# Transformer block with sparse attention, cross attention and an expert layer

A Trainium2 kernel in raw Bass, and a series of changes to it. Each change is traced through the code, then its result is given.

SP streams weight slots through a ring of four places in `ring_raw`. ACT copies each slot into `ring_hi`, DVE writes the remainder into `ring_lo`, and PE multiplies the halves with split activations into PSUM banks. `landed`, `hi_ready`, `lo_ready` and `slots_done` count each slot through these steps; SP refills a place after `lo_ready`, and `high` overwrites `ring_hi` after `slots_done` shows that the previous slot's matmuls have ended. Two weight pairs, slots 8 and 9 and slots 18 and 19, feed `compress`, which compresses blocks of keys and values. Attention units, residual norms, cross attention and a gathered expert layer follow, ordered by further semaphores, and SP stores the result.

## The inputs

The reference program's inputs, by name, type and shape:

~~~text
x: float32 [1, 256, 2048]
mem: float32 [1, 256, 2048]
w_in: float32 [1, 2048, 5656]
cmp_pe_k: float32 [1, 32, 128]
cmp_w1_k: float32 [1, 32, 128, 128]
cmp_w2_k: float32 [1, 128, 128]
cmp_pe_v: float32 [1, 32, 128]
cmp_w1_v: float32 [1, 32, 128, 128]
cmp_w2_v: float32 [1, 128, 128]
w_out: float32 [1, 2048, 2048]
ln1_g: float32 [1, 2048]
ln1_b: float32 [1, 2048]
xa_wq: float32 [1, 2048, 512]
xa_wkv: float32 [1, 2048, 1024]
xa_wo: float32 [1, 512, 2048]
ln2_g: float32 [1, 2048]
ln2_b: float32 [1, 2048]
peer_wq: float32 [1, 2048, 2048]
peer_subkeys: float32 [1, 8, 2, 128, 128]
peer_u: float32 [1, 16384, 2048]
peer_v: float32 [1, 16384, 2048]
ln3_g: float32 [1, 2048]
ln3_b: float32 [1, 2048]
~~~

## The kernel

This version passes the check below. Parts that the changes do not touch are left out, as marked.

~~~python
from contextlib import ExitStack
import concourse.bass as bass
from concourse import mybir
F32 = mybir.dt.float32
F32R = mybir.dt.float32r
U32 = mybir.dt.uint32
ALU = mybir.AluOpType
ACT = mybir.ActivationFunctionType
AX_X = mybir.AxisListType.X
P = 128
T = 256
TT = T // P
D = 2048
KO = D // P
NQ = D // 512
HD = 128
NSA_H, MOBA_H, GROUPS = 8, 8, 2
CMP_STRIDE, CMP_LEN = 16, 32
N_CMP = T // CMP_STRIDE - 1
XA_H = 4
PEER_H, NKEYS, TOPK = 8, 128, 16
SCALE = float(HD) ** -0.5
ALPHA = 2.0 ** 0.25
EPS = 1e-5
MASKED = -1.0e30
TAKEN = -3.0e38
SLOPES = [2.0 ** (-(i + 1) / 2.0) for i in range(16)]
S_KC = 0
S_W1K = 8
S_NQ = 10
S_W1V = 18
S_GATE = 20
S_V = 21
S_MQK = 33
S_WOUT = 49
S_XK = 65
S_XV = 69
S_XQ = 73
S_XO = 77
S_PQ = 81
EARLY_G = 5
S_U0 = 97
S_V0 = S_U0 + 8 * EARLY_G
S_PEER = S_V0 + 8 * EARLY_G
GROUPS_P = 16
LATE_G = GROUPS_P - EARLY_G
PER_G = 16
N_SLOTS = S_PEER + LATE_G * PER_G
N_EARLY = 8 * EARLY_G
R = 4
AHEAD = R - 1
RP = 8
RV = 4
RH = 3
ND = 192
NS = T - ND
PAIRS = PEER_H * TOPK
GATHERS = PAIRS * NS // P
BUFS = 3
N_NQ, N_GATE, N_MQK, N_XK, N_XQ, N_PQ, N_U = 8, 16, 17, 33, 37, 41, 57
B_KS, B_KW, B_NQ, B_MQ = 0, 2, 4, 12
A_X = 4
A_MIX = A_X + 4
A_MEM = A_MIX + 4
A_H1 = A_MEM + 8
A_XO = A_H1 + XA_H
A_H2 = A_XO + 8
UNITS = 24
DEEP = 3
QUAD = 4
STAGE_T = 16
SQ = STAGE_T // QUAD
N_STAGE = ND // STAGE_T
QUADS = ND // QUAD
WHILE_LOADING = 4
CHOICE_S = 8 * EARLY_G - QUADS // 4 - WHILE_LOADING
GELU_G = 8
IN_G, IN_LOADING, IN_V0, IN_LATE = 6, 2, 16, 10
IN_LATE_U = 7
class Steps:
    def __init__(self, eng, sem):
        self.eng, self.sem, self.n = eng, sem, 0
    def done(self, ins):
        ins.then_inc(self.sem, 1)
        self.n += 1
    def settle(self):
        self.eng.wait_ge(self.sem, self.n)
def build(nc, a):
    with ExitStack() as ctx:
        def sb(name, shape, dt=F32, c=ctx):
            return c.enter_context(nc.sbuf_tensor(name, shape, dt))
        def sem(name):
            return ctx.enter_context(nc.semaphore(name))
        bank = [ctx.enter_context(nc.psum_tensor(f"bank{i}", [P, 512], F32)) for i in range(8)]
# ... lines 95 to 100 left out
        with ExitStack() as c0:
            sb("below_split", [P, RV, 2048], c=c0)
            split_a = sb("split_a", [P, RH - 1, 2, 2048], F32R, c0)
            late_raw = sb("late_raw", [P, RP - RV, 2048], c=c0)
            gb3 = sb("gb3", [P, 2, D], c=c0)
        experts = sb("experts", [P, RP, 2048])
        early = sb("early", [P, 32, T])
        rows = sb("rows", [P, BUFS, D])
        hrow = sb("hrow", [P, D])
        ident = sb("ident", [P, P])
        stats = sb("stats", [P, TT, NQ, 6])
        mv2 = sb("mv2", [P, TT, 2])
        rstd = sb("rstd", [P, TT])
        with ExitStack() as c0:
            act_raw = sb("act_raw", [P, KO, T], c=c0)
        with ExitStack() as c0:
            CW = T + 16
            cmpT = sb("cmpT", [P, 4, CW], F32, c0)
            blocks_hl = sb("blocks_hl", [P, CMP_LEN, 2, 32], F32R, c0)
            hidT = sb("hidT", [P, 2, 32], F32, c0)
            hpart = sb("hpart", [P, 2, 32], F32, c0)
            pe_raw = sb("pe_raw", [P, 2, CMP_LEN], F32, c0)
            w2 = sb("w2", [P, 2, P], F32, c0)
        with ExitStack() as c0:
            heads = sb("heads", [P, KO, T], c=c0)
        hres = sb("hres", [P, TT, D])
        with ExitStack() as c1:
            qkT = sb("qkT", [P, 28, T], c=c1)
            vN = sb("vN", [P, TT, 1536], c=c1)
            dist = sb("dist", [P, 384], c=c1)
            distc = sb("distc", [P, TT, NSA_H, 16], c=c1)
            maskc = sb("maskc", [P, TT, NSA_H, 16], c=c1)
            pT = sb("pT", [P, 2, 384], c=c1)
# ... lines 134 to 197 left out
        SQUARES = [P, PEER_H, TOPK, TOPK]
        def early_chunk(k):
            flat = early[:].rearrange("p c t -> p (c t)")
            return flat[:, k * ND:(k + 1) * ND]
        def raw_slot(n):
            if n < N_EARLY:
                return experts[:, n % RP, :], x_part[n % RP], n // RP + 1
            if n < 2 * N_EARLY:
                m = n - N_EARLY
                return experts[:, m % RV, :], x_part[m % RV], N_EARLY // RP + m // RV + 1
            k = n - 2 * N_EARLY
            if k % RP < RV:
                return experts[:, k % RP, :], x_part[k % RP], N_EARLY // RP + N_EARLY // RV + k // RP + 1
            return late_raw[:, k % RP - RV, :], late_part[k % RP - RV], k // RP + 1
        def v_slot(m):
            return N_EARLY + m if m < N_EARLY else 2 * N_EARLY + PER_G * ((m - N_EARLY) // 8) + 8 + (m - N_EARLY) % 8
        def v_split(m):
            slot = split_b[:] if m % RH == 0 else split_a[:, m % RH - 1]
            return slot[:, 0, :], slot[:, 1, :]
        cand = pq[:, 0:8, :].rearrange("p h (i j) -> p h i j", i=TOPK)
        hot = pq[:, 8:16, :].rearrange("p h (i j) -> p h i j", i=TOPK)
        landed = [sem(f"landed{r}") for r in range(R)]
        hi_ready = sem("hi_ready")
        lo_ready = sem("lo_ready")
        slots_done = sem("slots_done")
        tb_out = sem("tb_out")
        blocks_ready = sem("blocks_ready")
        blocks_hi = sem("blocks_hi")
        blocks_lo = sem("blocks_lo")
        hid_part = sem("hid_part")
        hid_sum = sem("hid_sum")
        gate_psum = sem("gate_psum")
        act_nb = sem("act_nb")
        dve_nb = sem("dve_nb")
        x_landed = [sem(f"x_landed{i}") for i in range(4)]
        const_landed = sem("const_landed")
        mem_landed = sem("mem_landed")
        res_landed = sem("res_landed")
        gb_landed = sem("gb_landed")
        subk_landed = sem("subk_landed")
        act_hi = sem("act_hi")
        act_lo = sem("act_lo")
        pool_step = sem("pool_step")
# ... lines 241 to 307 left out
        eidx_landed = sem("eidx_landed")
        gpair_landed = sem("gpair_landed")
        row_landed = [sem(f"row_landed{i}") for i in range(BUFS)]
        row_used = sem("row_used")
        wpair_gelu = sem("wpair_gelu")
        wpair_ready = sem("wpair_ready")
        back_ready = sem("back_ready")
        stored = sem("stored")
        gdram = nc.dram_tensor("gate_matrix", (P, N_STAGE, P, STAGE_T), F32, kind="Internal").ap()
        block = ctx.enter_context(nc.Block())
        @block.sync
        def _(sp):
            for s in range(R):
                k = slice(4 * s, 4 * s + 4)
                sp.dma_start(act_raw[:, k, :], a["xT"][:, k, :]).then_inc(x_landed[s], 16)
                sp.dma_start(ring_raw[:, s, :], a["stream"][s]).then_inc(landed[s], 16)
            rounds = (S_U0 - R) // R
            with sp.Fori(0, rounds) as i:
                for r in range(R):
                    sp.wait_ge(lo_ready, i * R + (r + 1))
                    sp.dma_start(ring_raw[:, r, :], a["stream"][i * R + (R + r)]).then_inc(landed[r], 16)
            for s in range(R + rounds * R, S_U0):
                sp.wait_ge(lo_ready, s - R + 1)
                sp.dma_start(ring_raw[:, s % R, :], a["stream"][s]).then_inc(landed[s % R], 16)
            sp.wait_ge(lo_ready, S_U0)
            for x in range(RP):
                if x == R:
                    sp.wait_ge(slots_done, S_U0)
                sp.dma_start(experts[:, x, :], a["stream"][S_U0 + x]).then_inc(x_part[x], 16)
            for n in range(RP, N_SLOTS - S_U0):
                m, k = n - N_EARLY, n - 2 * N_EARLY
                if m < RV:
                    sp.wait_ge(u_done, n - RP + 1 if m < 0 else N_EARLY - RP + RV * (RP // RV - 2) + m + 1)
                elif k < RV:
                    sp.wait_ge(v_lo, m - RV + 1)
                elif k < RP:
                    sp.wait_ge(wt_ready, N_EARLY)
                else:
                    g, i = (k - RP) // PER_G, (k - RP) % PER_G
                    if i < 8:
                        sp.wait_ge(u_done, N_EARLY + 8 * g + i + 1)
                    else:
                        sp.wait_ge(v_lo, N_EARLY + 8 * g + i - 8 + 1)
                tile, landing, _ = raw_slot(n)
                sp.dma_start(tile, a["stream"][S_U0 + n]).then_inc(landing, 16)
            for j in range(NQ):
                sp.wait_ge(ln_ready, 16 + 2 * (j + 1))
                cols = slice(j * 512, (j + 1) * 512)
                sp.dma_start(a["out"].rearrange("(t p) d -> p t d", p=P)[:, :, cols], hres[:, :, cols]).then_inc(stored, 16)
            sp.wait_ge(stored, 16 * NQ)
        @block.gpsimd
        def _(pool):
# ... lines 360 to 396 left out
            pool.dma_start(subk[:], a["subkT"]).then_inc(subk_landed, 16)
            pool.iota(iota_row[:], [[1, P]], base=0, channel_multiplier=0, allow_small_or_imprecise_dtypes=True).then_inc(consts, 1)
            pool.wait_ge(slots_done, S_U0)
            for half in range(2):
                pool.dma_start(hrow[half * NS:(half + 1) * NS, :], hres[NS:P, 1, :]).then_inc(hrow_landed, 16)
# ... lines 402 to 422 left out
        def _(pe):
            PASSES = ((0, 0), (0, 1), (1, 0))
            ring = (ring_hi, ring_lo)
            act = (actT_hi, actT_lo)
            def block_slot(s, n, lap=None, fresh=None, tiles=(0, KO)):
                if tiles[0] == 0:
                    pe.wait_ge(lo_ready, s + 1 if lap is None else lap + (s + 1))
                for k in range(*tiles):
                    if fresh and k % 4 == 0:
                        pe.wait_ge(act_lo, fresh[k // 4])
                    for i, (w, x) in enumerate(PASSES):
                        last = pe.matmul(bank[n % 2][:, 0:T], ring[w][:, s % R, k * P:(k + 1) * P], act[x][:, k, :],
                                         start=(k == 0 and i == 0), stop=(k == KO - 1 and i == 2))
                if tiles[1] == KO:
                    last.then_inc(slots_done, 1)
            def row_slot(s, q, nq, outs, fresh=None):
                r = s % R
                pe.wait_ge(lo_ready, s + 1)
                if fresh:
                    pe.wait_ge(act_lo, fresh)
                for t in range(TT):
                    for j in range(4):
                        k = 4 * q + j
                        for n, (x, w) in enumerate(PASSES):
                            last = pe.matmul(outs[t][:, :], act[x][:, k, t * P:(t + 1) * P],
                                             ring[w][:, r, j * 512:(j + 1) * 512],
                                             start=(q == 0 and j == 0 and n == 0),
                                             stop=(q == nq - 1 and j == 3 and n == 2))
                last.then_inc(slots_done, 1)
            def pair(m):
                return bank[2 + 2 * (m % 2)], bank[3 + 2 * (m % 2)]
            for n in range(8):
                if n >= 2:
                    pe.wait_ge(tb_out, n - 1)
                block_slot(S_KC + n, n, fresh=(1, 2, 3, 4) if n == 0 else None)
            def compress(kv):
                out = bank[6 + kv]
                pe.wait_ge(blocks_lo, kv + 1)
                for half in range(2):
                    s = (S_W1K, S_W1V)[kv] + half
                    pe.wait_ge(lo_ready, s + 1)
                    for j in range(16):
                        l = 16 * half + j
                        w = [ring[i][:, s % R, j * P:(j + 1) * P] for i in range(2)]
                        pe.matmul(out[:, 0:64], w[0], blocks_hl[:, l].rearrange("p c n -> p (c n)"), start=(l == 0),
                                  stop=(l == CMP_LEN - 1), skip_group_check=True)
                        last = pe.matmul(out[:, 0:32], w[1], blocks_hl[:, l, 0, :], start=False, stop=(l == CMP_LEN - 1),
                                         skip_group_check=True)
                    last.then_inc(slots_done, 1)
            compress(0)
            for b in range(NSA_H):
                pe.wait_ge(tb_out, N_NQ + b - 1)
                block_slot(S_NQ + b, N_NQ + b)
            pe.wait_ge(const_landed, 32)
            pe.wait_ge(hid_ready, 1)
            pe.matmul(bank[6][:, 128:160], w2[:, 0, :], hidT[:, 0, :], start=True, stop=True).then_inc(kc_psum, 1)
            compress(1)
            pe.wait_ge(tb_out, N_GATE - 1)
            block_slot(S_GATE, N_GATE)
            for q in range(4):
                row_slot(S_V + q, q, 4, pair(0))
            pe.wait_ge(tb_out, N_GATE + 1)
            pe.wait_ge(hid_ready, 2)
            for t in range(TT):
                last = pe.transpose(bank[7][:, t * P:(t + 1) * P], gateT[:, t * P:(t + 1) * P], ident[:])
# ... lines 488 to 513 left out
            def scores(u):
                qb, kb, _, _ = units[u]
                out = bank[4 + u % 2]
                pe.matmul(out[:, 0:P], qkT[:, qb, 0:P], qkT[:, kb, 0:P], start=True, stop=True)
                pe.matmul(out[:, P:384], qkT[:, qb, P:T], qkT[:, kb, :], start=True, stop=True).then_inc(s_ready, 1)
            def turn(u):
                pe.wait_ge(p_ready, 2 * (u + 1))
                if u >= 2:
                    pe.wait_ge(pt_out, u - 1)
                for i in range(3):
                    last = pe.transpose(bank[6 + u % 2][:, i * P:(i + 1) * P], z[:, u % DEEP, i * P:(i + 1) * P], ident[:])
                last.then_inc(pt_done, 1)
            def weigh(u):
# ... lines 527 to 538 left out
                pe.matmul(out[:, P:T], vN[:, 1, vcol:vcol + P], pT[:, u % 2, T:384], start=False, stop=True,
                          skip_group_check=True).then_inc(pv_done, 1)
            done = 0
            def moba_blocks(upto):
                nonlocal done
                while done < min(upto, 2 * MOBA_H):
                    pe.wait_ge(tb_out, N_MQK + done - 1)
                    block_slot(S_MQK + done, N_MQK + done)
                    done += 1
# ... lines 548 to 576 left out
            def turn_residual(kq, banks, ready):
                pe.wait_ge(ln_ready, ready)
                for t in range(TT):
                    for i in range(4):
                        k = 4 * kq + i
                        last = pe.transpose(bank[banks[t]][:, i * P:(i + 1) * P], hres[:, t, k * P:(k + 1) * P], ident[:])
                    last.then_inc(ht_done, 1)
# ... lines 584 to 639 left out
            def early_slot(k, tiles=(0, KO)):
                if tiles[0] == 0:
                    pe.wait_ge(tb_out, N_U + k - 1)
                    pe.wait_ge(x_part[k % RP], 16 * (k // RP + 1))
                for ko in range(*tiles):
                    last = pe.matmul(bank[(N_U + k) % 2][:, 0:ND], experts[:, k % RP, ko * P:(ko + 1) * P], h2T[:, ko, :],
                                     start=(ko == 0), stop=(ko == KO - 1))
                if tiles[1] == KO:
                    last.then_inc(u_done, 1)
# ... lines 649 to 668 left out
            def split_products(c, hi, lo, banks, first, final):
                both, small = banks
                pe.matmul(both[:, :], w_split[:, c, 0:P], hi, start=first, stop=False, skip_group_check=True)
                pe.matmul(both[:, :], w_split[:, c, 2 * P:3 * P], hi, start=False, stop=False, skip_group_check=True)
                pe.matmul(small[:, :], w_split[:, c, P:2 * P], hi, start=first, stop=False, skip_group_check=True)
                pe.matmul(both[:, :], w_split[:, c, 0:P], lo, start=False, stop=final, skip_group_check=True)
                return pe.matmul(small[0:ND - P, :], w_split[:, c, P:ND], lo, start=False, stop=final, skip_group_check=True)
# ... lines 676 to 691 left out
            def folded(j):
                pe.wait_ge(v_out, 4 + 2 * (NQ * (LATE_G - 1) + j + 1))
                if j >= 2:
                    pe.wait_ge(dve_nb, 16 + j - 1)
                cols = slice(j * 512, (j + 1) * 512)
                pe.matmul(bank[6 + j % 2][:, :], fold[:, 0:P], accC[:, cols], start=True, stop=False)
                pe.matmul(bank[6 + j % 2][:, :], fold[:, NS:NS + P], hrow[:, cols], start=False, stop=True).then_inc(back_ready, 1)
            for g in range(LATE_G):
                for i in range(8):
# ... lines 701 to 714 left out
                for j in range(NQ):
                    pe.wait_ge(v_out, 4 + max(0, 2 * (NQ * g + j - 1)))
                    for half in range(2):
# ... lines 718 to 720 left out
                        for c4 in range(4):
                            c = 4 * half + c4
                            if j == 0:
                                pe.wait_ge(w_ready, N_EARLY + 8 * g + c + 1)
                            cols = slice(c4 * 512, (c4 + 1) * 512)
                            last = split_products(c, hi[:, cols], lo[:, cols], pair(j), c == 0, c == 7)
                        last.then_inc(v_used, 1)
                    if g == LATE_G - 1 and j:
                        if j == 1:
                            pe.wait_ge(row_used, 2 * GATHERS)
                        folded(j - 1)
            folded(NQ - 1)
        @block.scalar
        def _(act):
            st = Steps(act, act_step)
            def high(s, lap=None):
                r, laps = s % R, 16 * (s // R + 1)
                act.wait_ge(landed[r], laps if lap is None else lap * (16 // R) + laps)
                if lap is not None:
                    act.wait_ge(slots_done, lap + (s - AHEAD))
                elif s >= R:
                    act.wait_ge(slots_done, s - AHEAD)
                act.copy(ring_hi[:, r, :], ring_raw[:, r, :]).then_inc(hi_ready, 1)
            def deviation(n):
                act.wait_ge(var_ready, n)
                act.activation(rstd[:], rstd[:], ACT.Sqrt).then_inc(rstd_ready, 1)
            def rows_out(s, m, dst):
                act.wait_ge(slots_done, s + 1)
                for t in range(TT):
                    act.copy(dst(t), bank[2 + 2 * (m % 2) + t][:, :]).then_inc(act_nb, 1)
            def block_out(s, n, dst, scale=None, lap=None):
                act.wait_ge(slots_done, s + 1 if lap is None else lap + (s + 1))
                if scale is None:
                    ins = act.copy(dst, bank[n % 2][:, 0:T])
                else:
                    ins = act.mul(dst, bank[n % 2][:, 0:T], scale)
                ins.then_inc(tb_out, 1)
            for k in range(4):
                q = slice(4 * k, 4 * k + 4)
                act.wait_ge(x_landed[k], 16)
                act.copy(actT_hi[:, q, :], act_raw[:, q, :]).then_inc(act_hi, 1)
                if k < AHEAD:
                    high(k)
            for n in range(8):
                high(n + AHEAD)
                if n == 0:
                    act.wait_ge(act_lo, A_X)
                block_out(n, n, cmpT[:, n, 0:T] if n < 4 else qkT[:, n - 4, :])
            def blocks_high(kv):
                act.wait_ge(blocks_ready, kv + 1)
                act.copy(blocks_hl[:, :, 0, :], blocks[:]).then_inc(blocks_hi, 1)
            def hidden(kv):
                act.wait_ge(slots_done, (S_W1K, S_W1V)[kv] + 2)
                act.copy(hpart[:, kv, :], bank[6 + kv][:, 32:64]).then_inc(hid_part, 1)
                act.wait_ge(hid_sum, kv + 1)
                act.activation(hidT[:, kv, :], hpart[:, kv, :], ACT.Gelu_apprx_tanh).then_inc(hid_ready, 1)
            blocks_high(0)
            for s in range(S_W1K, S_NQ):
                high(s + AHEAD)
            hidden(0)
            blocks_high(1)
            for b in range(NSA_H):
                high(S_NQ + b + AHEAD)
                block_out(S_NQ + b, N_NQ + b, qkT[:, B_NQ + b, :], SCALE)
            act.wait_ge(kc_psum, 1)
            act.copy(kcT[:], bank[6][:, 128:160]).then_inc(kc_ready, 1)
            for s in range(S_W1V, S_GATE):
                high(s + AHEAD)
            hidden(1)
            high(S_GATE + AHEAD)
            block_out(S_GATE, N_GATE, gateT[:])
            for s in range(S_V, S_MQK):
                high(s + AHEAD)
# ... lines 794 to 804 left out
            for b in range(2):
                act.wait_ge(vc_psum, b + 1)
                act.copy(vcm[:, 4 * b:4 * b + 4, :].rearrange("p h d -> p (h d)"), bank[4 + b][:, :]).then_inc(vc_ready, 1)
            act.wait_ge(pct_psum, 1)
            act.copy(pcT[:], bank[7][:, 0:T]).then_inc(pct_ready, 1)
            units = causal_units()
            def exponentials(u):
                act.wait_ge(nm_ready, u + 1)
                for t, (c0, c1) in enumerate(((0, P), (P, 384))):
                    act.activation(z[:, u % DEEP, c0:c1], z[:, u % DEEP, c0:c1], ACT.Exp, bias=nm[:, u % DEEP, t:t + 1],
                                   accum_out=rs[:, u % DEEP, t:t + 1]).then_inc(e_done, 1)
            def turned_out(u):
                act.wait_ge(pt_done, u + 1)
                if u >= 2:
                    act.wait_ge(pv_done, u - 1)
                act.copy(pT[:, u % 2, :], bank[6 + u % 2][:, 0:384]).then_inc(pt_out, 1)
            def out_of_bank(u):
                h, i, kind = units[u][2], u // 3, u % 3
                if kind:
                    act.wait_ge(pv_done, u + 1)
                    act.copy(heads[:, h, :], bank[3 if kind == 2 else 2][:, 0:T]).then_inc(head_out, 1)
            done = 0
            def moba_blocks(upto):
                nonlocal done
                while done < min(upto, 2 * MOBA_H):
                    high(S_MQK + done + AHEAD)
                    block_out(S_MQK + done, N_MQK + done, qkT[:, B_MQ + done, :], SCALE if done % 2 == 0 else None)
                    done += 1
            moba_blocks(2)
            exponentials(0)
            for u in range(UNITS + 2):
# ... lines 836 to 841 left out
                if u < UNITS:
                    moba_blocks(3 + (2 * u + 2) // 3)
            act.wait_ge(slots_done, S_WOUT)
            for k in range(4):
                q = slice(4 * k, 4 * k + 4)
                act.wait_ge(head_out, 16)
                act.copy(actT_hi[:, q, :], heads[:, q, :]).then_inc(act_hi, 1)
            for s in range(S_WOUT, S_XK):
                high(s + AHEAD)
                if s >= S_XK - 4:
                    k = s - (S_XK - 4)
                    q = slice(4 * k, 4 * k + 4)
                    act.wait_ge(mem_landed, 16)
                    act.wait_ge(slots_done, s + 1)
                    act.copy(actT_hi[:, q, :], mem_raw[:, q, :]).then_inc(act_hi, 1)
            high(S_XK + AHEAD)
            deviation(1)
# ... lines 859 to 862 left out
            def residual_high(kq, first):
                for t in range(TT):
                    act.wait_ge(ht_done, first + 2 * kq + t + 1)
                    act.copy(actT_hi[:, 4 * kq:4 * kq + 4, t * P:(t + 1) * P],
                             bank[HT_BANKS[kq % 2][t]][:].rearrange("p (k t) -> p k t", k=4)).then_inc(act_hi, 1)
            for q in range(4):
                high(S_XV + q + AHEAD)
                act.wait_ge(slots_done, S_XV + q + 1)
                residual_high(q, 0)
            rows_out(S_XV + 3, 7, lambda t: xv[:, t, :])
# ... lines 873 to 880 left out
            for h in range(XA_H):
                act.wait_ge(xt_done, h + 1)
                if h >= 2:
                    act.wait_ge(xo_done, h - 1)
                act.copy(xpT[:, h % 2, :], bank[6 + h % 2][:, :]).then_inc(xt_out, 1)
                act.wait_ge(xo_done, h + 1)
                act.copy(actT_hi[:, h, :], bank[h % 2][:, 0:T]).then_inc(act_hi, 1)
            for j in range(NQ):
                high(S_XO + j + AHEAD)
            deviation(2)
            act.wait_ge(slots_done, S_PQ)
            for q in range(4):
                for t, n in ((0, P), (1, ND - P)):
                    act.wait_ge(ht_done, 8 + 2 * q + t + 1)
                    turned = bank[HT_BANKS[q % 2][t]][:].rearrange("p (k t) -> p k t", k=4)
                    act.copy(actT_hi[:, 4 * q:4 * q + 4, t * P:(t + 1) * P], turned).then_inc(act_hi, 1)
                    act.copy(h2T[:, 4 * q:4 * q + 4, t * P:t * P + n], turned[:, :, 0:n]).then_inc(h2_ready, 1)
            for b in range(16):
                if b + AHEAD < 16:
# ... lines 900 to 902 left out
            for i in range(4):
                act.copy(sc[:, 4 * i:4 * i + 4, :].rearrange("p b k -> p (b k)"), bank[i][:, :]).then_inc(key_out, 1)
            def early_activation(k):
                act.wait_ge(u_done, k + 1)
                act.activation(early_chunk(k), bank[(N_U + k) % 2][:, 0:ND], ACT.Gelu_apprx_tanh).then_inc(tb_out, 1)
            for k in range(CHOICE_S):
                early_activation(k)
# ... lines 910 to 931 left out
            def load_gates(q):
                if q >= 2:
                    act.wait_ge(wt_ready, 4 * (q - 1))
                act.dma_start(gbuf[:, q % 2], gdram[:, :, 4 * q:4 * q + 4, :]).then_inc(g_landed[q % 2], 16)
            def v_high(m):
                tile, landing, count = raw_slot(v_slot(m))
                act.wait_ge(landing, 16 * count)
                if m >= RH:
                    act.wait_ge(v_used, m - RH + 1)
                elif m:
                    act.wait_ge(u_done, N_EARLY - 4 + 2 * m)
                act.copy(v_split(m)[0], tile).then_inc(v_hi, 1)
            def w_high(c):
                act.wait_ge(wt_ready, c + 1)
                if c >= 8:
                    act.wait_ge(v_used, c - 7 if c < N_EARLY else c - c % 8)
                act.copy(w_split[:, c % 8, 0:ND], wt[:, c % 2, :]).then_inc(w_hi, 1)
                if c % 4 == 3 and c // 4 + 2 < 4 * 8:
                    load_gates(c // 4 + 2)
# ... lines 951 to 967 left out
            for n, j in enumerate(V0_LAST):
                if n < NQ - 1:
                    act.wait_ge(v_bank, n + 1)
                else:
                    act.wait_ge(v_used, N_EARLY)
                act.copy(accC[:, j * 512:(j + 1) * 512], bank[V0_BANKS[j][1]][:, :]).then_inc(c_out, 1)
            for g in range(EARLY_G, GROUPS_P):
                for i in range(8):
                    c = 8 * g + i
                    act.wait_ge(u_done, c + 1)
                    act.wait_ge(wt_ready, c - 1)
                    act.activation(ga[:, i % 2, :], bank[(N_U + i) % 2][:, 0:ND], ACT.Gelu_apprx_tanh).then_inc(tb_out, 1)
                    if i:
                        w_high(c - 1)
# ... lines 982 to 985 left out
                    if i + RH < 8:
                        v_high(8 * g + i + RH)
                if g == GELU_G:
                    act.wait_ge(row_used, GATHERS)
                    act.activation(wpair[:], apair[:], ACT.Gelu_apprx_tanh).then_inc(wpair_gelu, 1)
            deviation(3)
        @block.vector
        def _(dve):
            st = Steps(dve, dve_step)
            def low(s, lap=None):
                r = s % R
                dve.wait_ge(hi_ready, s + 1 if lap is None else lap + (s + 1))
                dve.tensor_tensor(ring_lo[:, r, :], ring_raw[:, r, :], ring_hi[:, r, :].bitcast(F32),
                                  ALU.subtract).then_inc(lo_ready, 1)
            def part(ap, src):
                return dve.tensor_tensor(ap[1], src, ap[0].bitcast(F32), ALU.subtract)
            for k in range(4):
                q = slice(4 * k, 4 * k + 4)
                dve.wait_ge(act_hi, k + 1)
                part((actT_hi[:, q, :], actT_lo[:, q, :]), act_raw[:, q, :]).then_inc(act_lo, 1)
                if k < AHEAD:
                    low(k)
            dve.wait_ge(act_lo, A_X)
            st.done(dve.memset(cmpT[:, :, T:], 0.0))
            for s in range(4):
                low(s + AHEAD)
            def blocks_sum(kv):
                dve.wait_ge(const_landed, 32)
                for g in range(GROUPS):
                    src = cmpT[:, 2 * kv + g, 0:CW]
                    windows = bass.AP(src.tensor, src.offset, [src.ap[0], [1, CMP_LEN], [CMP_STRIDE, 16]])
                    ins = dve.tensor_tensor(blocks[:, :, 16 * g:16 * g + 16], windows,
                                            pe_raw[:, kv, :].unsqueeze(2).broadcast_to([P, CMP_LEN, 16]), ALU.add)
                    st.done(ins)
                st.settle()
                dve.sem_inc(blocks_ready, 1)
            def blocks_low(kv):
                dve.wait_ge(blocks_hi, kv + 1)
                part((blocks_hl[:, :, 0, :], blocks_hl[:, :, 1, :]), blocks[:]).then_inc(blocks_lo, 1)
            def hidden_sum(kv):
                dve.wait_ge(hid_part, kv + 1)
                dve.tensor_tensor(hpart[:, kv, :], hpart[:, kv, :], bank[6 + kv][:, 0:32], ALU.add).then_inc(hid_sum, 1)
            dve.wait_ge(tb_out, 4)
            st.settle()
            blocks_sum(0)
            for s in range(4, S_W1K):
                low(s + AHEAD)
            blocks_low(0)
            for s in range(S_W1K, S_NQ):
                low(s + AHEAD)
            hidden_sum(0)
            blocks_sum(1)
            blocks_low(1)
            for s in range(S_NQ, S_GATE):
                low(s + AHEAD)
                if s == S_NQ:
                    dve.wait_ge(blocks_lo, 2)
                    st.done(dve.memset(hid_m[:], 0.0))
            hidden_sum(1)
            dve.wait_ge(hid_ready, 2)
            st.settle()
            for h in range(NSA_H):
                g = h // (NSA_H // GROUPS)
                ins = dve.tensor_copy(hid_m[:, h, 16 * h:16 * h + N_CMP], hidT[:, 1, 16 * g:16 * g + N_CMP])
            ins.then_inc(hidm_ready, 1)
            for s in range(S_GATE, S_V + 5):
                low(s + AHEAD)
            dve.wait_ge(gate_exp, 1)
            gflat = gates[:].rearrange("p t h b -> p (t h b)")
            st.done(dve.tensor_scalar(gflat, gflat, 1.0, None, ALU.add))
            st.settle()
            st.done(dve.reciprocal(gflat, gflat))
            dve.wait_ge(sc_psum, 1)
# ... lines 1059 to 1086 left out
            def biased(u):
                h = units[u][2]
                slope = SLOPES[2 * h] if h < NSA_H else SLOPES[2 * (h - NSA_H) + 1]
                dve.wait_ge(s_ready, u + 1)
                if u >= DEEP:
                    dve.wait_ge(pt_done, u - DEEP + 1)
                dve.scalar_tensor_tensor(out=z[:, u % DEEP, :], in0=dist[:], scalar=slope, in1=bank[4 + u % 2][:, 0:384],
                                         op0=ALU.mult, op1=ALU.add).then_inc(z_done, 1)
                dve.wait_ge(z_done, u + 1)
                for t, (c0, c1) in enumerate(((0, P), (P, 384))):
                    ins = dve.tensor_reduce(nm[:, u % DEEP, t:t + 1], z[:, u % DEEP, c0:c1], AX_X, ALU.max, negate=True)
                ins.then_inc(nm_ready, 1)
            def normed(u):
                h = units[u][2]
                dve.wait_ge(e_done, 2 * (u + 1))
                if u >= DEEP:
                    dve.wait_ge(p_ready, 2 * (u - DEEP + 1))
                ins = dve.reciprocal(rr[:, u % DEEP, :], rs[:, u % DEEP, :])
                if h < NSA_H:
                    st.done(ins)
                    st.settle()
                    ins = dve.tensor_tensor(rr[:, u % DEEP, :], rr[:, u % DEEP, :], gates[:, :, h, 1 + u % 3], ALU.mult)
                ins.then_inc(r_ready, 1)
            done = 0
            def moba_blocks(upto):
                nonlocal done
                while done < min(upto, 2 * MOBA_H):
                    low(S_MQK + done + AHEAD)
                    done += 1
# ... lines 1116 to 1125 left out
            def add_rows(s, bank0, j, scale, nb, stat):
                for t in range(TT):
                    h = hres[:, t, j * 512:(j + 1) * 512]
                    dve.scalar_tensor_tensor(out=h, in0=h, scalar=scale, in1=bank[bank0 + t][:, :], op0=ALU.mult,
                                             op1=ALU.add).then_inc(dve_nb, 1)
                if stat:
                    dve.wait_ge(dve_nb, nb)
                    for t in range(TT):
                        st.done(dve.bn_stats(stats[:, t, j, :], hres[:, t, j * 512:(j + 1) * 512]))
            def norm(gains, n, meanwhile=()):
# ... lines 1136 to 1146 left out
                for j in range(NQ + 1):
# ... lines 1148 to 1155 left out
                    if j:
                        c = slice((j - 1) * 512, j * 512)
                        dve.wait_ge(dve_step, marked)
                        for t in range(TT):
                            dve.scalar_tensor_tensor(out=hres[:, t, c], in0=hres[:, t, c], scalar=rstd[:, t:t + 1],
                                                     in1=gains[:, 1, c], op0=ALU.mult, op1=ALU.add).then_inc(ln_ready, 1)
                    if spare and j == 2:
                        spare.pop(0)()
            def add_folded(j):
                h = hres[:, 1, j * 512:(j + 1) * 512]
                dve.wait_ge(back_ready, j + 1)
                dve.scalar_tensor_tensor(out=h, in0=h, scalar=ALPHA, in1=bank[6 + j % 2][:, :], op0=ALU.mult,
                                         op1=ALU.add).then_inc(dve_nb, 1)
                dve.wait_ge(dve_nb, 16 + j + 1)
                st.done(dve.bn_stats(stats[:, 1, j, :], h))
            def residual_low(kq, hi_first):
                for t in range(TT):
                    dve.wait_ge(act_hi, hi_first + 2 * kq + t + 1)
                    if hi_first == A_XO:
                        dve.wait_ge(h2_ready, 2 * kq + t + 1)
                    sl = (slice(None), slice(4 * kq, 4 * kq + 4), slice(t * P, (t + 1) * P))
                    part((actT_hi[sl], actT_lo[sl]),
                         bank[HT_BANKS[kq % 2][t]][:].rearrange("p (k t) -> p k t", k=4)).then_inc(act_lo, 1)
            for k in range(4):
                q = slice(4 * k, 4 * k + 4)
                dve.wait_ge(act_hi, A_X + k + 1)
                part((actT_hi[:, q, :], actT_lo[:, q, :]), heads[:, q, :]).then_inc(act_lo, 1)
            for j in range(NQ):
                for q in range(4):
                    s = S_WOUT + 4 * j + q
                    low(s + AHEAD)
                    if j == NQ - 1:
                        k = slice(4 * q, 4 * q + 4)
                        dve.wait_ge(act_hi, A_MIX + q + 1)
                        part((actT_hi[:, k, :], actT_lo[:, k, :]), mem_raw[:, k, :]).then_inc(act_lo, 1)
                dve.wait_ge(slots_done, s + 1)
                dve.wait_ge(res_landed, 16)
                add_rows(s, 2 + 2 * ((3 + j) % 2), j, ALPHA, 2 * (j + 1), True)
# ... lines 1194 to 1213 left out
            for h in range(XA_H):
                dve.wait_ge(act_hi, A_H1 + h + 1)
                part((actT_hi[:, h, :], actT_lo[:, h, :]), bank[h % 2][:, 0:T]).then_inc(act_lo, 1)
            for j in range(NQ):
                s = S_XO + j
                low(s + AHEAD)
                dve.wait_ge(slots_done, s + 1)
                add_rows(s, 2 + 2 * (j % 2), j, ALPHA, 8 + 2 * (j + 1), True)
            norm(gb, 2)
# ... lines 1223 to 1312 left out
            def gathers(upto):
                nonlocal seen
                while seen < min(upto, 2 * GATHERS):
                    gathered(seen)
                    seen += 1
# ... lines 1318 to 1330 left out
            def v_low(m):
                hi, lo = v_split(m)
                dve.wait_ge(v_hi, m + 1)
                dve.tensor_tensor(lo, raw_slot(v_slot(m))[0], hi.bitcast(F32), ALU.subtract).then_inc(v_lo, 1)
            def gated(src, c):
                if c % 4 == 0:
                    dve.wait_ge(g_landed[c // 4 % 2], 16 * (c // 8 + 1))
                if c >= 2:
                    dve.wait_ge(w_ready, c - 1)
                staged = lambda ap: ap.rearrange("p (s t) -> p s t", s=N_STAGE)
                dve.tensor_tensor(staged(wt[:, c % 2, :]), staged(src), gbuf[:, c // 4 % 2, :, c % 4, :],
                                  ALU.mult).then_inc(wt_ready, 1)
            def w_low(c):
                dve.wait_ge(w_hi, c + 1)
                w, whole = w_split[:, c % 8, :], wt[:, c % 2, :]
                dve.tensor_tensor(w[:, ND:2 * P], whole[:, P:ND], w[:, P:ND].bitcast(F32), ALU.subtract)
                dve.tensor_tensor(w[:, 2 * P:3 * P], whole[:, 0:P], w[:, 0:P].bitcast(F32), ALU.subtract).then_inc(w_ready, 1)
            def gather_experts(g, j):
                cols = slice(j * 512, (j + 1) * 512)
                outs = (2 + 2 * (j % 2), 3 + 2 * (j % 2))
                dve.wait_ge(v_used, 8 * g + 2 * j + 2)
                dve.wait_ge(v_out, 4 + max(0, 2 * (NQ * (g - EARLY_G - 1) + j + 1)))
                dve.tensor_tensor(hres[:, 0, cols], hres[:, 0, cols], bank[outs[0]][:, :], ALU.add).then_inc(v_out, 1)
                dve.tensor_tensor(accC[:, cols], accC[:, cols], bank[outs[1]][:, :], ALU.add).then_inc(v_out, 1)
            gathers(IN_G + IN_LOADING // 2)
            v_low(0)
# ... lines 1357 to 1373 left out
            for n, j in enumerate(V0_LAST):
# ... lines 1375 to 1379 left out
                dve.scalar_tensor_tensor(out=h, in0=h, scalar=ALPHA, in1=bank[V0_BANKS[j][0]][:, :], op0=ALU.mult,
                                         op1=ALU.add).then_inc(v_out, 1)
            dve.wait_ge(c_out, NQ)
            for g in range(EARLY_G, GROUPS_P):
# ... lines 1384 to 1409 left out
HT_BANKS = ((6, 7), (2, 3))
# ... lines 1411 to 1413 left out
def causal_units():
    units = []
    for h in range(NSA_H):
        g = h // (NSA_H // GROUPS)
        units.append((B_NQ + h, B_KS + g, h, g * HD))
        units.append((B_NQ + h, B_KW + g, h, 256 + g * HD))
        units.append((B_MQ + 2 * h, B_MQ + 2 * h + 1, NSA_H + h, 512 + h * HD))
    return units
# ... lines 1422 to 1424 left out
    def columns(w):
        n = w.shape[1] // P
        return w.reshape(KO, P, n, P).transpose(2, 1, 0, 3).reshape(n, P, KO * P)
    def rows(w):
        q, n = w.shape[0] // 512, w.shape[1] // 512
        return w.reshape(q, 4, P, n, 512).transpose(3, 0, 2, 1, 4).reshape(n * q, P, 2048)
# ... lines 1431 to 1469 left out
def kernel(**inputs):
    import concourse.bacc as bacc
    from concourse.bass_utils import run_bass_kernel_spmd
    nc = bacc.Bacc("TRN2", target_bir_lowering=False, num_devices=1)
    arrays = lay_out(inputs)
    aps = {n: nc.dram_tensor(f"in_{n}", v.shape, F32, kind="ExternalInput").ap() for n, v in arrays.items()}
    aps["out"] = nc.dram_tensor("out", (T, D), F32, kind="ExternalOutput").ap()
    build(nc, aps)
    r = run_bass_kernel_spmd(nc, [{f"in_{n}": v for n, v in arrays.items()}], core_ids=[0])
    return r.results[0]["out"].reshape(1, T, D)
~~~

## The check

Each version is built for the chip and then run in the instruction-level simulator with its race detector on. The run must end, and the outputs must be finite and agree with the reference within bounds. A version can fail by a data race (a PSUM bank conflict among them), a semaphore race, a deadlock, NaN or inf, wrong values, a read of memory that it has not written, or a refusal by the build. The simulator fills memory that was never written with NaN and refuses most reads of bytes that still belong to an earlier tile.

## Change 1, to the kernel above

~~~diff
--- before.py
+++ after.py
@@ -65,6 +65,7 @@
 A_H1 = A_MEM + 8
 A_XO = A_H1 + XA_H
 A_H2 = A_XO + 8
+PLAIN = (S_W1K, S_W1K + 1, S_W1V, S_W1V + 1)
 UNITS = 24
 DEEP = 3
 QUAD = 4
@@ -116,9 +117,7 @@
         with ExitStack() as c0:
             CW = T + 16
             cmpT = sb("cmpT", [P, 4, CW], F32, c0)
-            blocks_hl = sb("blocks_hl", [P, CMP_LEN, 2, 32], F32R, c0)
             hidT = sb("hidT", [P, 2, 32], F32, c0)
-            hpart = sb("hpart", [P, 2, 32], F32, c0)
             pe_raw = sb("pe_raw", [P, 2, CMP_LEN], F32, c0)
             w2 = sb("w2", [P, 2, P], F32, c0)
         with ExitStack() as c0:
@@ -321,13 +320,10 @@
                 k = slice(4 * s, 4 * s + 4)
                 sp.dma_start(act_raw[:, k, :], a["xT"][:, k, :]).then_inc(x_landed[s], 16)
                 sp.dma_start(ring_raw[:, s, :], a["stream"][s]).then_inc(landed[s], 16)
-            rounds = (S_U0 - R) // R
-            with sp.Fori(0, rounds) as i:
-                for r in range(R):
-                    sp.wait_ge(lo_ready, i * R + (r + 1))
-                    sp.dma_start(ring_raw[:, r, :], a["stream"][i * R + (R + r)]).then_inc(landed[r], 16)
-            for s in range(R + rounds * R, S_U0):
+            for s in range(R, S_U0):
                 sp.wait_ge(lo_ready, s - R + 1)
+                if s - R in PLAIN:
+                    sp.wait_ge(slots_done, s - R + 1)
                 sp.dma_start(ring_raw[:, s % R, :], a["stream"][s]).then_inc(landed[s % R], 16)
             sp.wait_ge(lo_ready, S_U0)
             for x in range(RP):
@@ -456,18 +452,14 @@
                     pe.wait_ge(tb_out, n - 1)
                 block_slot(S_KC + n, n, fresh=(1, 2, 3, 4) if n == 0 else None)
             def compress(kv):
-                out = bank[6 + kv]
-                pe.wait_ge(blocks_lo, kv + 1)
+                pe.wait_ge(blocks_ready, kv + 1)
                 for half in range(2):
                     s = (S_W1K, S_W1V)[kv] + half
-                    pe.wait_ge(lo_ready, s + 1)
+                    pe.wait_ge(landed[s % R], 16 * (s // R + 1))
                     for j in range(16):
                         l = 16 * half + j
-                        w = [ring[i][:, s % R, j * P:(j + 1) * P] for i in range(2)]
-                        pe.matmul(out[:, 0:64], w[0], blocks_hl[:, l].rearrange("p c n -> p (c n)"), start=(l == 0),
-                                  stop=(l == CMP_LEN - 1), skip_group_check=True)
-                        last = pe.matmul(out[:, 0:32], w[1], blocks_hl[:, l, 0, :], start=False, stop=(l == CMP_LEN - 1),
-                                         skip_group_check=True)
+                        last = pe.matmul(bank[6 + kv][:, 0:32], ring_raw[:, s % R, j * P:(j + 1) * P], blocks[:, l, :],
+                                         start=(l == 0), stop=(l == CMP_LEN - 1))
                     last.then_inc(slots_done, 1)
             compress(0)
             for b in range(NSA_H):
@@ -740,7 +732,8 @@
                     act.wait_ge(slots_done, lap + (s - AHEAD))
                 elif s >= R:
                     act.wait_ge(slots_done, s - AHEAD)
-                act.copy(ring_hi[:, r, :], ring_raw[:, r, :]).then_inc(hi_ready, 1)
+                n = 1 if s in PLAIN else 2048
+                act.copy(ring_hi[:, r, 0:n], ring_raw[:, r, 0:n]).then_inc(hi_ready, 1)
             def deviation(n):
                 act.wait_ge(var_ready, n)
                 act.activation(rstd[:], rstd[:], ACT.Sqrt).then_inc(rstd_ready, 1)
@@ -766,19 +759,12 @@
                 if n == 0:
                     act.wait_ge(act_lo, A_X)
                 block_out(n, n, cmpT[:, n, 0:T] if n < 4 else qkT[:, n - 4, :])
-            def blocks_high(kv):
-                act.wait_ge(blocks_ready, kv + 1)
-                act.copy(blocks_hl[:, :, 0, :], blocks[:]).then_inc(blocks_hi, 1)
             def hidden(kv):
                 act.wait_ge(slots_done, (S_W1K, S_W1V)[kv] + 2)
-                act.copy(hpart[:, kv, :], bank[6 + kv][:, 32:64]).then_inc(hid_part, 1)
-                act.wait_ge(hid_sum, kv + 1)
-                act.activation(hidT[:, kv, :], hpart[:, kv, :], ACT.Gelu_apprx_tanh).then_inc(hid_ready, 1)
-            blocks_high(0)
+                act.activation(hidT[:, kv, :], bank[6 + kv][:, 0:32], ACT.Gelu_apprx_tanh).then_inc(hid_ready, 1)
             for s in range(S_W1K, S_NQ):
                 high(s + AHEAD)
             hidden(0)
-            blocks_high(1)
             for b in range(NSA_H):
                 high(S_NQ + b + AHEAD)
                 block_out(S_NQ + b, N_NQ + b, qkT[:, B_NQ + b, :], SCALE)
@@ -995,7 +981,8 @@
             def low(s, lap=None):
                 r = s % R
                 dve.wait_ge(hi_ready, s + 1 if lap is None else lap + (s + 1))
-                dve.tensor_tensor(ring_lo[:, r, :], ring_raw[:, r, :], ring_hi[:, r, :].bitcast(F32),
+                n = 1 if s in PLAIN else 2048
+                dve.tensor_tensor(ring_lo[:, r, 0:n], ring_raw[:, r, 0:n], ring_hi[:, r, 0:n].bitcast(F32),
                                   ALU.subtract).then_inc(lo_ready, 1)
             def part(ap, src):
                 return dve.tensor_tensor(ap[1], src, ap[0].bitcast(F32), ALU.subtract)
@@ -1019,30 +1006,19 @@
                     st.done(ins)
                 st.settle()
                 dve.sem_inc(blocks_ready, 1)
-            def blocks_low(kv):
-                dve.wait_ge(blocks_hi, kv + 1)
-                part((blocks_hl[:, :, 0, :], blocks_hl[:, :, 1, :]), blocks[:]).then_inc(blocks_lo, 1)
-            def hidden_sum(kv):
-                dve.wait_ge(hid_part, kv + 1)
-                dve.tensor_tensor(hpart[:, kv, :], hpart[:, kv, :], bank[6 + kv][:, 0:32], ALU.add).then_inc(hid_sum, 1)
             dve.wait_ge(tb_out, 4)
             st.settle()
             blocks_sum(0)
             for s in range(4, S_W1K):
                 low(s + AHEAD)
-            blocks_low(0)
             for s in range(S_W1K, S_NQ):
                 low(s + AHEAD)
-            hidden_sum(0)
+            dve.wait_ge(slots_done, S_W1K + 2)
             blocks_sum(1)
-            blocks_low(1)
             for s in range(S_NQ, S_GATE):
                 low(s + AHEAD)
-                if s == S_NQ:
-                    dve.wait_ge(blocks_lo, 2)
-                    st.done(dve.memset(hid_m[:], 0.0))
-            hidden_sum(1)
             dve.wait_ge(hid_ready, 2)
+            st.done(dve.memset(hid_m[:], 0.0))
             st.settle()
             for h in range(NSA_H):
                 g = h // (NSA_H // GROUPS)
~~~

The change runs `compress` as plain matmuls on `ring_raw` and `blocks`, narrows the `PLAIN` split copies to one column, drops `blocks_hl` and `hpart`, and unrolls the refill loop. Two things are to be checked: whether every read of a `PLAIN` slot in `ring_raw` ends before its refill, and whether `hidT`, `pe_raw`, `w2` and `hid_m` share no live bytes with other buffers.

Slot 8 lies in ring place 0. `compress(0)` reads it once `landed[0]` is 48, and its last matmul raises `slots_done` to 9. `high(8)` and `low(8)` read column 0; `low(8)` waits for `hi_ready` 9 and raises `lo_ready` to 9. The refill with slot 12 waits for both counts at 9, so all three readers have finished. Slots 9, 18 and 19 meet the same two waits at 10, 19 and 20.

`cmpT` takes 4352 bytes per partition, so `hidT`, `pe_raw` and `w2` now fill bytes 4352 to 5888, where `blocks_hl` lay. The kernel above clears `hid_m` between the filling of `blocks_hl` and its reading by `compress(1)`, so `hid_m` lies elsewhere. Within `act_raw` the three move from the last quarter to the second, which `part` reads earlier. ACT writes `heads[:, 4, :]` and `heads[:, 5, :]` only after `kc_psum`, both counts of `vc_psum`, and `nm_ready`, which DVE raises behind its copies out of `hidT`. The clearing of `hid_m` waits for `hid_ready` 2, hence for the last read of `blocks`.

Verdict: it passes the check.

Result: the version passed the check.

## Change 2, on top of change 1

~~~diff
--- before.py
+++ after.py
@@ -221,10 +221,6 @@
         slots_done = sem("slots_done")
         tb_out = sem("tb_out")
         blocks_ready = sem("blocks_ready")
-        blocks_hi = sem("blocks_hi")
-        blocks_lo = sem("blocks_lo")
-        hid_part = sem("hid_part")
-        hid_sum = sem("hid_sum")
         gate_psum = sem("gate_psum")
         act_nb = sem("act_nb")
         dve_nb = sem("dve_nb")
@@ -732,8 +728,7 @@
                     act.wait_ge(slots_done, lap + (s - AHEAD))
                 elif s >= R:
                     act.wait_ge(slots_done, s - AHEAD)
-                n = 1 if s in PLAIN else 2048
-                act.copy(ring_hi[:, r, 0:n], ring_raw[:, r, 0:n]).then_inc(hi_ready, 1)
+                act.copy(ring_hi[:, r, :], ring_raw[:, r, :]).then_inc(hi_ready, 1)
             def deviation(n):
                 act.wait_ge(var_ready, n)
                 act.activation(rstd[:], rstd[:], ACT.Sqrt).then_inc(rstd_ready, 1)
~~~

The change deletes the semaphores `blocks_hi`, `blocks_lo`, `hid_part` and `hid_sum`, and makes `high` copy all 2048 columns for every slot again. Two things are to be checked: whether no remaining instruction names a deleted semaphore, and whether the full-width copy of a `PLAIN` slot into `ring_hi` is ordered against the slot's landing, its refill and earlier matmul reads.

The printed kernel counts `blocks_hi` in `blocks_high`, `blocks_lo` in `blocks_low`, `hid_part` in `hidden` and `hid_sum` in `hidden_sum`. It awaits them in `blocks_low`, `compress`, the clearing of `hid_m`, `hidden_sum` and `hidden`. In the version it starts from three of these functions are gone, `compress` waits for `blocks_ready` and `landed`, `hidden` applies Gelu straight to the bank, and the clearing follows `hid_ready`. Both ends of all four semaphores are gone with them.

`high(8)` waits for `landed[0]` 48, the third load of place 0, and for `slots_done` 5, when slot 4's matmuls have finished with `ring_hi[:, 0, :]`. Its copy raises `hi_ready` to 9, and `low(8)` waits for that and raises `lo_ready` to 9. The refill with slot 12 waits for `lo_ready` 9 and `slots_done` 9, so the read of all 2048 columns ends before it. `compress(0)` reads `ring_raw` beside the copy and does not write it. Slots 9, 18 and 19 have the same waits, with refills at 10, 19 and 20.

Verdict: it passes the check.

Result: the version passed the check.

## Change 3, to the kernel above

~~~diff
--- before.py
+++ after.py
@@ -217,6 +217,9 @@
         cand = pq[:, 0:8, :].rearrange("p h (i j) -> p h i j", i=TOPK)
         hot = pq[:, 8:16, :].rearrange("p h (i j) -> p h i j", i=TOPK)
         landed = [sem(f"landed{r}") for r in range(R)]
+        first_landed = [sem(f"first_landed{q}") for q in range(3)] + [landed[0]]
+        first_hi = sem("first_hi")
+        first_lo = sem("first_lo")
         hi_ready = sem("hi_ready")
         lo_ready = sem("lo_ready")
         slots_done = sem("slots_done")
@@ -317,9 +320,11 @@
         block = ctx.enter_context(nc.Block())
         @block.sync
         def _(sp):
-            for s in range(R):
-                k = slice(4 * s, 4 * s + 4)
-                sp.dma_start(act_raw[:, k, :], a["xT"][:, k, :]).then_inc(x_landed[s], 16)
+            for q in range(4):
+                k, c = slice(4 * q, 4 * q + 4), slice(512 * q, 512 * q + 512)
+                sp.dma_start(act_raw[:, k, :], a["xT"][:, k, :]).then_inc(x_landed[q], 16)
+                sp.dma_start(ring_raw[:, 0, c], a["stream"][0][:, c]).then_inc(first_landed[q], 16)
+            for s in range(1, R):
                 sp.dma_start(ring_raw[:, s, :], a["stream"][s]).then_inc(landed[s], 16)
             rounds = (S_U0 - R) // R
             with sp.Fori(0, rounds) as i:
~~~

The change loads stream slot 0 in four column pieces interleaved with the `xT` pieces, the first three counted on new `first_landed` semaphores and the last on `landed[0]`. Two things are to be checked: whether the counts on `landed[0]` still match the laps that `high` awaits, and whether every piece of slot 0 has landed before `high(0)` and `low(0)` read `ring_raw`.

`landed[0]` now receives 16 from the fourth column piece of slot 0, while the first three pieces count on semaphores of their own. `high(0)` waits for 16. The `Fori` loop adds 16 for slot 4, and `high(4)` waits for 32, so the counts still equal `16 * (s // R + 1)`. Slot 4's load waits for `lo_ready` 1, so no other load shares the count with the piece.

`high(0)` names only the fourth piece. SP issues the four pieces in order, each over 128 partitions on both sides. The Trainium skill's page "DMA: Bandwidth & Descriptors" splits such a transfer over all 16 SDMA engines, and makes each engine's semaphore increment a strongly ordered write that lands only after every earlier write from that engine. The fourth piece's full 16 therefore proves that every engine's share of pieces 0 to 2 is in `ring_raw` as well. `low(0)` reads after `hi_ready` 1, which the copy of `high(0)` raises, so both readers find all 2048 columns.

Verdict: it passes the check.

Result: the version passed the check.

## Change 4, on top of change 2

~~~diff
--- before.py
+++ after.py
@@ -728,7 +728,8 @@
                     act.wait_ge(slots_done, lap + (s - AHEAD))
                 elif s >= R:
                     act.wait_ge(slots_done, s - AHEAD)
-                act.copy(ring_hi[:, r, :], ring_raw[:, r, :]).then_inc(hi_ready, 1)
+                n = 1 if s in PLAIN else 2048
+                act.copy(ring_hi[:, r, 0:n], ring_raw[:, r, 0:n]).then_inc(hi_ready, 1)
             def deviation(n):
                 act.wait_ge(var_ready, n)
                 act.activation(rstd[:], rstd[:], ACT.Sqrt).then_inc(rstd_ready, 1)
~~~

The change makes `high` copy one column instead of 2048 into `ring_hi` for the slots in `PLAIN`. Two things are to be checked: whether every column of `ring_hi` that `low` or a matmul reads holds the data meant for that read, and whether `hi_ready` and `lo_ready` still count each slot once and in order.

For slot 8 `high` copies one column into `ring_hi[:, 0, 0:1]`, and columns 1 to 2047 keep slot 4's high parts. `low(8)` has `n = 1` as well and subtracts column 0 alone, behind `hi_ready` 9. The matmuls of slots 8, 9, 18 and 19 are those of `compress`, which take `ring_raw` and `blocks`. The next matmul on place 0 is slot 12's, after `lo_ready` 13, when `high(12)` and `low(12)` have rewritten all 2048 columns. Each reader finds its own slot's data.

Every `high` still ends in one `act.copy` that adds 1 to `hi_ready`, and every `low` in one `tensor_tensor` that adds 1 to `lo_ready`. ACT calls `high` for slots 0 to 2, 3 to 10, 11 and 12, 13 to 20, and so on upward; DVE calls `low` in rising order too. Both queues are strict FIFO, and each increment rides on the engine instruction itself, so `hi_ready` at s + 1 means that slots 0 to s are copied. The narrower copy alters no count.

Verdict: it passes the check.

Result: the version passed the check.

## Change 5, on top of change 2

~~~diff
--- before.py
+++ after.py
@@ -317,9 +317,10 @@
                 sp.dma_start(act_raw[:, k, :], a["xT"][:, k, :]).then_inc(x_landed[s], 16)
                 sp.dma_start(ring_raw[:, s, :], a["stream"][s]).then_inc(landed[s], 16)
             for s in range(R, S_U0):
-                sp.wait_ge(lo_ready, s - R + 1)
                 if s - R in PLAIN:
                     sp.wait_ge(slots_done, s - R + 1)
+                else:
+                    sp.wait_ge(lo_ready, s - R + 1)
                 sp.dma_start(ring_raw[:, s % R, :], a["stream"][s]).then_inc(landed[s % R], 16)
             sp.wait_ge(lo_ready, S_U0)
             for x in range(RP):
@@ -728,7 +729,8 @@
                     act.wait_ge(slots_done, lap + (s - AHEAD))
                 elif s >= R:
                     act.wait_ge(slots_done, s - AHEAD)
-                act.copy(ring_hi[:, r, :], ring_raw[:, r, :]).then_inc(hi_ready, 1)
+                n = 1 if s in PLAIN else 2048
+                act.copy(ring_hi[:, r, 0:n], ring_raw[:, r, 0:n]).then_inc(hi_ready, 1)
             def deviation(n):
                 act.wait_ge(var_ready, n)
                 act.activation(rstd[:], rstd[:], ACT.Sqrt).then_inc(rstd_ready, 1)
~~~

The change makes the refill after a `PLAIN` slot wait on `slots_done` alone instead of also on `lo_ready`, and narrows that slot's `high` copy to one column. Two things are to be checked: whether `high` and `low` have finished reading a `PLAIN` slot of `ring_raw` before its refill starts, and whether no consumer needs the `ring_hi` columns left uncopied.

`high(8)` reads column 0 of place 0 in `ring_raw`. In ACT's strict FIFO queue `block_out(5)` stands behind it and raises `tb_out` to 6, for which `block_slot` of slot 7 waits. `slots_done` 9 thus covers `high(8)`.

`low(8)` also reads `ring_raw[:, 0, 0:1]`, after `hi_ready` 9. DVE raises `blocks_ready` to 1 before `low(7)`, and slot 7's matmuls wait for `lo_ready` 8, which `low(7)` raises. Before slot 8's matmuls `compress(0)` waits for `blocks_ready` and `landed[0]` only, so `slots_done` 9 proves DVE through `low(7)` and says nothing of `low(8)`. SP's earlier load of slot 11 waited for `lo_ready` 8, again `low(7)`. Slot 12's load now waits for `slots_done` 9 alone and writes place 0 while `low(8)` may still read it: a data race on `ring_raw`.

The uncopied `ring_hi` columns have no consumer, since `low(8)` takes column 0 and `compress` takes `ring_raw`. The raced value reaches only `ring_lo[:, 0, 0:1]`, which `low(12)` rewrites before slot 12's matmuls, so a chip's output would not be harmed; the check's rule is broken.

Verdict: it fails with a data race.

Result: the version failed with a data race.

~~~text
RaceCondition: Single-core race (core 0)
WRITE(ring_raw) without proper synchronization with prior op READ(ring_raw) which is DVE instruction #16, but this WRITE is only synchronized with DVE instructions through #15. The current op is SDMA packets on HWDGE queue of SP (qSPDynamicHW) engines 0,1,2,3,4,5,6,7,8,9,10,11,12,13,14,15 (#16 on engine 0).
Prior Instruction I-13334 : DVE TensorTensor wait:S[hi_ready]>=9 out=[dt.float32r@ring_lo_set:[[8192, 128], [1, 1]]] in=[dt.float32@ring_raw_set:[[8192, 128], [1, 1]], dt.float32@ring_hi_set:[[8192, 128], [1, 1]]] op=AluOpType.subtract  update:S[lo_ready]++1
[cut]
~~~

## Change 6, on top of change 2

~~~diff
--- before.py
+++ after.py
@@ -728,7 +728,8 @@
                     act.wait_ge(slots_done, lap + (s - AHEAD))
                 elif s >= R:
                     act.wait_ge(slots_done, s - AHEAD)
-                act.copy(ring_hi[:, r, :], ring_raw[:, r, :]).then_inc(hi_ready, 1)
+                n = 1 if s in PLAIN else 2048
+                act.copy(ring_hi[:, r, 0:n], ring_raw[:, r, 0:n]).then_inc(hi_ready, 1)
             def deviation(n):
                 act.wait_ge(var_ready, n)
                 act.activation(rstd[:], rstd[:], ACT.Sqrt).then_inc(rstd_ready, 1)
@@ -976,8 +977,7 @@
             def low(s, lap=None):
                 r = s % R
                 dve.wait_ge(hi_ready, s + 1 if lap is None else lap + (s + 1))
-                n = 1 if s in PLAIN else 2048
-                dve.tensor_tensor(ring_lo[:, r, 0:n], ring_raw[:, r, 0:n], ring_hi[:, r, 0:n].bitcast(F32),
+                dve.tensor_tensor(ring_lo[:, r, :], ring_raw[:, r, :], ring_hi[:, r, :].bitcast(F32),
                                   ALU.subtract).then_inc(lo_ready, 1)
             def part(ap, src):
                 return dve.tensor_tensor(ap[1], src, ap[0].bitcast(F32), ALU.subtract)
~~~

The change narrows the `high` copy of a `PLAIN` slot to one column and widens the matching `low` subtraction to all 2048 columns. Two things are to be checked: whether the `ring_hi` columns that `low` reads beyond the first were written earlier and are stable, and whether no matmul uses the `ring_lo` contents that result.

`low(8)` subtracts all 2048 columns of `ring_hi[:, 0, :]`. Column 0 comes from `high(8)`, and columns 1 to 2047 from `high(4)`, a full copy because 4 is not in `PLAIN`; both are complete at `hi_ready` 9. Slots 9, 18 and 19 follow slots 5, 14 and 15 in their places, all full copies. The next writer, `high(12)`, waits for `landed[0]` 64, and SP issues that load after `lo_ready` 9, which `low(8)` raises on completion. The columns are written and stand still. That same `lo_ready` 9 keeps the refill off the wider read of `ring_raw`.

The result, in columns 1 to 2047 slot 8's raw values less slot 4's high parts, goes to `ring_lo[:, 0, :]`. Slot 4's matmuls have left that place, because `high(8)` waited for `slots_done` 5. Slot 8's matmuls in `compress(0)` read `ring_raw` and `blocks`. The next matmul on place 0 belongs to slot 12 and waits for `lo_ready` 13, when `low(12)` has overwritten all 2048 columns. No product takes the mixed values.

Verdict: it passes the check.

Result: the version passed the check.

## Change 7, on top of change 2

~~~diff
--- before.py
+++ after.py
@@ -722,13 +722,17 @@
         def _(act):
             st = Steps(act, act_step)
             def high(s, lap=None):
+                if s in PLAIN:
+                    act.sem_inc(hi_ready, 1)
+                    return
                 r, laps = s % R, 16 * (s // R + 1)
                 act.wait_ge(landed[r], laps if lap is None else lap * (16 // R) + laps)
                 if lap is not None:
                     act.wait_ge(slots_done, lap + (s - AHEAD))
                 elif s >= R:
                     act.wait_ge(slots_done, s - AHEAD)
-                act.copy(ring_hi[:, r, :], ring_raw[:, r, :]).then_inc(hi_ready, 1)
+                n = 1 if s in PLAIN else 2048
+                act.copy(ring_hi[:, r, 0:n], ring_raw[:, r, 0:n]).then_inc(hi_ready, 1)
             def deviation(n):
                 act.wait_ge(var_ready, n)
                 act.activation(rstd[:], rstd[:], ACT.Sqrt).then_inc(rstd_ready, 1)
~~~

The change replaces the waits and copy in `high` for `PLAIN` slots with a bare `act.sem_inc(hi_ready, 1)`, while `low` still subtracts one column. Two things are to be checked: whether a count on `hi_ready` still implies that all earlier `high` copies have completed, and whether `low` reads `ring_raw` and writes `ring_lo` for `PLAIN` slots only after the landing and earlier matmuls.

In the version it starts from every count on `hi_ready` rides on an `act.copy`. For slot 8 the early return leaves a bare `act.sem_inc(hi_ready, 1)`, a sequencer instruction. The Trainium skill's page "PSUM — Partial Sum Buffer" says that the sequencer waits for prior instructions to be dispatched, not to complete, so copies ahead of it may be outstanding. `low(6)` waits for `hi_ready` 7, meant as the copy of slot 6, but six copies and this increment also make 7. Nothing holds the increment until `low(6)` has passed its wait: the return skips both waits of `high`, and the wait before it, `slots_done` 5 in `block_out(4)`, proves `lo_ready` 5, so DVE only through `low(4)`. DVE may subtract `ring_hi[:, 2, :]` before slot 6's copy is written there.

The second place breaks too. `low(8)` waits only for `hi_ready` 9, with no wait for `landed[0]` 48, so it can read `ring_raw[:, 0, 0:1]` during slot 8's load. It runs behind the increment to 9, so the semaphore race is met first.

Verdict: it fails with a semaphore race.

Result: the version failed with a semaphore race.

~~~text
SemaphoreRace: Activation (I-11307) increments semaphore 104:hi_ready from 8 to 9 and is not ordered after DVE (I-13319)'s wait for it >= 7, which can be met by Activation (I-11299) (incremented it to 7) and also by this update: on hardware the wait may pass after either.
~~~

## Change 8, on top of change 2

~~~diff
--- before.py
+++ after.py
@@ -317,9 +317,10 @@
                 sp.dma_start(act_raw[:, k, :], a["xT"][:, k, :]).then_inc(x_landed[s], 16)
                 sp.dma_start(ring_raw[:, s, :], a["stream"][s]).then_inc(landed[s], 16)
             for s in range(R, S_U0):
-                sp.wait_ge(lo_ready, s - R + 1)
                 if s - R in PLAIN:
                     sp.wait_ge(slots_done, s - R + 1)
+                else:
+                    sp.wait_ge(lo_ready, s - R + 1)
                 sp.dma_start(ring_raw[:, s % R, :], a["stream"][s]).then_inc(landed[s % R], 16)
             sp.wait_ge(lo_ready, S_U0)
             for x in range(RP):
@@ -722,6 +723,9 @@
         def _(act):
             st = Steps(act, act_step)
             def high(s, lap=None):
+                if s in PLAIN:
+                    act.sem_inc(hi_ready, 1)
+                    return
                 r, laps = s % R, 16 * (s // R + 1)
                 act.wait_ge(landed[r], laps if lap is None else lap * (16 // R) + laps)
                 if lap is not None:
~~~

The change makes the refill after a `PLAIN` slot wait on `slots_done` alone, and replaces that slot's `high` work with a bare `act.sem_inc(hi_ready, 1)`. Two things are to be checked: whether the one-column `low` read of `ring_raw` falls between the slot's landing and its refill, and whether each `hi_ready` count still proves that earlier `ring_hi` copies are complete.

Slot 8 is loaded into place 0 and takes `landed[0]` to 48. `high(8)` now returns before any wait, and `low(8)` waits only for `hi_ready` 9, so no line puts its read of `ring_raw[:, 0, 0:1]` behind the landing. At the other end slot 12's load waits only for `slots_done` 9, which `compress(0)` raises without waiting for `low(8)`. The read is loose at both ends, but `low(8)` itself stands behind the step of `hi_ready` from 8 to 9.

That step is the earlier break. It is `act.sem_inc(hi_ready, 1)`, which the sequencer performs; by the Trainium skill's page "PSUM — Partial Sum Buffer" it follows the dispatch of earlier copies, not their completion. `low(6)` waits for `hi_ready` 7. The copy of slot 6 can supply that count, and so can this increment on top of six copies. ACT's preceding wait, `slots_done` 5 in `block_out(4)`, covers DVE only through `low(4)`. The count no longer proves that `ring_hi[:, 2, :]` holds slot 6's copy: a semaphore race on `hi_ready`, met before either fault at `ring_raw`.

Verdict: it fails with a semaphore race.

Result: the version failed with a semaphore race.

~~~text
SemaphoreRace: Activation (I-11303) increments semaphore 104:hi_ready from 8 to 9 and is not ordered after DVE (I-13315)'s wait for it >= 7, which can be met by Activation (I-11295) (incremented it to 7) and also by this update: on hardware the wait may pass after either.
~~~
